# A change to a kernel

A Trainium2 kernel in raw Bass for eight cores. Each change is traced through the code before it is run; then its result is given, and at the end why.

## The inputs

From the reference program:

~~~python
D_MODEL = 1024
BATCH = 8
SEQ = 2048
DEPTH = 4
N_MIXERS = 3
N_A_LAYERS = (DEPTH + 2) // 3
N_B_LAYERS = (DEPTH + 1) // 3
N_C_LAYERS = DEPTH // 3
A_CHUNK = 128
A_GROUPS = 8
A_WIDTH = 3 * D_MODEL
A_GROUP_DIM = A_WIDTH // A_GROUPS
B_WIDTH = D_MODEL
B_WINDOWS = (2, 4, 8, 16)
B_GROUPS = len(B_WINDOWS)
B_GROUP_DIM = B_WIDTH // B_GROUPS
C_WIDTH = D_MODEL
C_KERNEL = 31
MLP_HIDDEN = 4 * D_MODEL
EPS = 1e-6
kernel_name = "interleaved_gmlp_pool_conformer_trunk"
def setup_inputs(seed: int = 0) -> dict:
    key = jax.random.key(seed)
    ks = iter(jax.random.split(key, 32))
    def nrm(shape, scale):
        return jax.random.normal(next(ks), shape, jnp.float32) * scale
    def gain(shape, noise=0.05):
        return 1.0 + nrm(shape, noise)
    na, nb, nc = N_A_LAYERS, N_B_LAYERS, N_C_LAYERS
    return {
        "x": nrm((BATCH, SEQ, D_MODEL), 1.0),
        "norm_mix": gain((DEPTH, D_MODEL)),
        "norm_mlp": gain((DEPTH, D_MODEL)),
        "norm_final": gain((D_MODEL,)),
        "a_w_in": nrm((na, D_MODEL, 2 * A_WIDTH), D_MODEL ** -0.5),
        "a_b_in": nrm((na, 2 * A_WIDTH), 0.01),
        "a_vn_g": gain((na, A_WIDTH)),
        "a_vn_b": nrm((na, A_WIDTH), 0.01),
        "a_w_s": nrm((na, A_GROUPS, A_CHUNK, A_CHUNK), A_CHUNK ** -0.5),
        "a_b_s": gain((na, A_GROUPS, A_CHUNK), 0.1),
        "a_w_out": nrm((na, A_WIDTH, D_MODEL), A_WIDTH ** -0.5),
        "b_w_in": nrm((nb, D_MODEL, B_WIDTH), D_MODEL ** -0.5),
        "b_w_grp": nrm((nb, B_GROUPS, B_GROUP_DIM, B_GROUP_DIM), B_GROUP_DIM ** -0.5),
        "b_b_grp": nrm((nb, B_GROUPS, B_GROUP_DIM), 0.01),
        "b_scale": gain((nb, B_WIDTH), 0.1),
        "b_w_out": nrm((nb, B_WIDTH, D_MODEL), B_WIDTH ** -0.5),
        "c_w_in": nrm((nc, D_MODEL, 2 * C_WIDTH), D_MODEL ** -0.5),
        "c_w_dw": nrm((nc, C_KERNEL, C_WIDTH), C_KERNEL ** -0.5),
        "c_b_dw": nrm((nc, C_WIDTH), 0.01),
        "c_ln_g": gain((nc, C_WIDTH)),
        "c_ln_b": nrm((nc, C_WIDTH), 0.01),
        "c_w_out": nrm((nc, C_WIDTH, D_MODEL), C_WIDTH ** -0.5),
        "m_w1": nrm((DEPTH, D_MODEL, MLP_HIDDEN), D_MODEL ** -0.5),
        "m_w2": nrm((DEPTH, MLP_HIDDEN, D_MODEL), MLP_HIDDEN ** -0.5),
    }
~~~

## The kernel

This version passes the check below. Parts that the changes do not touch are left out, as marked.

~~~python
import numpy as np
from contextlib import ExitStack
import concourse.bass as bass
import concourse.mybir as mybir
from concourse.bass_utils import run_bass_kernel_spmd
F32 = mybir.dt.float32
BF16 = mybir.dt.bfloat16
AF = mybir.ActivationFunctionType
ALU = mybir.AluOpType
D = 1024
KC = 8
AW = 3072
# ... lines 13 to 18 left out
NSQ = 5
# ... lines 20 to 41 left out
PCOLS, NPCOL = _pvec_layout()
# ... lines 43 to 46 left out
    pv = np.zeros((128, NPCOL), dtype=np.float32)
# ... lines 48 to 96 left out
    def up(self, sem, *keys, by=1):
        n = self.count.get(sem, 0) + by
        self.count[sem] = n
        for key in keys:
            if self.silent and key in self.at:
                raise ValueError(f"marked twice: {key}")
            self.at[key] = (sem, n)
        return self.sems[sem], by
# ... lines 105 to 112 left out
    def wait_ge(self, key):
        if key is None or self.marks.silent:
            return
        sem, n = self.marks.at[key]
        if self.seen.get(sem, 0) < n:
            self.seen[sem] = n
            self.e.wait_ge(self.marks.sems[sem], n)
class Ring:
# ... lines 121 to 127 left out
    def take(self, use, among=None):
        slot = next(s for s in self.order if among is None or s in among)
        self.order.remove(slot)
        self.order.append(slot)
        old, self.held[slot] = self.held[slot], use
# ... lines 133 to 138 stand in the diff
    return 9 * l + (1 if fb is None else 2 + fb)
def build_program():
    nc = bass.Bass("TRN2", target_bir_lowering=False)
# ... lines 142 to 161 left out
    def sb(name, shape, dt, stack=es):
        return stack.enter_context(nc.sbuf_tensor(name, list(shape), dt))
# ... lines 164 to 172 left out
    up = mark.up
    xT = sb("xT", (128, KC, S), F32)
    pv = sb("pv", (128, NPCOL), F32)
# ... lines 176 to 178 left out
    invc = sb("invc", (128, 16), F32)
    onesm = sb("onesm", (128, 128), BF16)
    epst = sb("epst", (128, 1), F32)
    ring = [sb(f"ring{i}", (128, SLOT_ELEMS), BF16) for i in range(NSLOT)]
    sqb = [sb(f"rsq{i}", (128, 512), BF16) for i in range(NSQ)]
    sdb = [sb(f"rsd{i}", (128, 512), F32) for i in range(2)]
# ... lines 185 to 194 stand in the diff
        a_wmb = sb("a_wmb", (128, 8, 128), BF16, ph)
        a_brow = sb("a_brow", (128, AW), BF16, ph)
        a_uT = sb("a_uT", (128, ACJ, 512), BF16, ph)
        a_gt = [sb(f"a_gt{i}", (128, 512), F32, ph) for i in range(2)]
        a_stats = sb("a_stats", (128, 4, 6, 6), F32, ph)
        a_mv = sb("a_mv", (128, 4, 2), F32, ph)
# ... lines 201 to 207 left out
    with ExitStack() as ph:
# ... lines 209 to 211 left out
        b_pooled = sb("b_pooled", (128, KC, 512), BF16, ph)
        b_bsp = sb("b_bsp", (128, 8), F32, ph)
        b_fx = sb("b_fx", (128, 2, 16), F32, ph)
    with ExitStack() as ph:
        c_reg = sb("c_reg", (128, 32768), BF16, ph)
        c_y = sb("c_y", (128, 2, 512), BF16, ph)
# ... lines 218 to 224 stand in the diff
    c_cT = [h[:].rearrange("p a b -> p (a b)").bitcast(F32) for h in hTp]
    bank_ring, w_ring, sq_ring, sd_ring = Ring(8), Ring(NSLOT), Ring(NSQ), Ring(2)
    def xs(kc, tt):
        return xT[:, kc, tt * 512:(tt + 1) * 512]
    def slot(r, use):
        return r.of.get(use, 0) if mark.silent else r.of[use]
    def bank(use):
        return banks[slot(bank_ring, use)]
# ... lines 233 to 238 stand in the diff
        return ("x", 7, 3, xv(l - 1, 7)) if l else None
    def pe_take(pe, use, among=None):
        i, old = bank_ring.take(use, among)
        if old is not None:
            pe.wait_ge(("drained", old))
        return banks[i]
    def pe_stat(pe, k):
        bk = pe_take(pe, ("stat", k))
        for kc in range(KC):
# ... lines 248 to 287 stand in the diff
            pe_stat(pe, ("f", 3, tt))
        elif tt < 3:
            pe_stat(pe, ("n", l + 1, tt))
    def pe_mixer_a(pe, l):
        def bias_rows():
            for vp in range(6):
                bk = pe_take(pe, ("bv", l, vp))
                pe.wait_ge(("bvr", l))
# ... lines 296 to 302 stand in the diff
                        pe.wait_ge(("wst", l))
# ... lines 304 to 310 stand in the diff
                        pe.e.matmul(bk[:], lhsT=onesf[:], rhs=a_wmf[:, half * 4:half * 4 + 4, :], start=True, stop=True).then_inc(
                            *up("banks", ("rs", l, half)))
                for c in range(4):
                    bk = pe_take(pe, ("v", l, tt, vp, c))
                    pe.wait_ge(("w", "wv", l, tt, vp))
                    pe.wait_ge(("h", l, tt, 7))
                    w = w_slot(("wv", l, tt, vp), 8)
                    for kc in range(KC):
                        mm = pe.e.matmul(bk[:], lhsT=hTp[tt % 2][:, kc, c * 128:(c + 1) * 128], rhs=w[:, kc, :], start=(kc == 0), stop=(kc == 7))
# ... lines 320 to 337 left out
        def o_part(tt):
            for dc in range(KC):
                bk = pe_take(pe, ("o", l, tt, dc))
                pe.wait_ge(("w", "wo", l, tt, dc // 2, 0))
                pe.wait_ge(("w", "wo", l, tt, dc // 2, 1))
                ws = [w_slot(("wo", l, tt, dc // 2, h), 16) for h in range(2)]
                for cj in range(ACJ):
                    pe.wait_ge(("gu", l, tt, cj))
                    mm = pe.e.matmul(bk[:], lhsT=ws[cj // 12][:, cj % 12, dc % 2 * 128:(dc % 2 + 1) * 128], rhs=a_uT[:, cj, :],
                                     start=(cj == 0), stop=(cj == 23))
                keys = [("o", l, tt, dc)] + ([("w_used", ("wo", l, tt, dc // 2, h)) for h in range(2)] if dc % 2 else [])
# ... lines 349 to 357 stand in the diff
            for cj in range(ACJ):
                u_group(tt, cj)
                if l == 0 and tt == 0 and cj == 14:
                    pe_stat(pe, ("n", l, 1))
# ... lines 362 to 368 left out
    def pe_mixer_b(pe, l):
# ... lines 370 to 392 left out
        def o_part(tt, h):
            for dc in range(4 * h, 4 * h + 4):
# ... lines 395 to 398 left out
                for kc in range(KC):
                    mm = pe.e.matmul(bk[:], lhsT=w[:, kc, dc % 4 * 128:(dc % 4 + 1) * 128], rhs=hTp[tt % 2][:, kc, :], start=(kc == 0), stop=(kc == 7))
                keys = [("bo", tt, dc)] + ([("w_used", ("bo", tt, h))] if dc % 4 == 3 else [])
                mm.then_inc(*up("banks", *keys))
        p_part(0)
        p_part(1)
        p_part(2)
        g_part(0)
# ... lines 407 to 414 stand in the diff
        def glu(tt):
            for dc in range(KC):
                for n in ("ca", "cg"):
                    bk = pe_take(pe, (n, tt, dc))
                    pe.wait_ge(("w", n, dc // 4))
                    pe.wait_ge(("h", l, tt, 7))
                    w = w_slot((n, dc // 4), 8)
                    for kc in range(KC):
                        mm = pe.e.matmul(bk[:], lhsT=w[:, kc, dc % 4 * 128:(dc % 4 + 1) * 128], rhs=hTp[tt % 2][:, kc, :], start=(kc == 0), stop=(kc == 7))
                    mm.then_inc(*up("banks", (n, tt, dc)))
        def conv(dc):
# ... lines 426 to 429 left out
            for j in range(4):
                bk = pe_take(pe, ("cv", dc, j), LOW)
                for c in range(8):
                    w0, w1 = (w_slot((n, dc % 2), 32)[:, j * 8 + c, :] for n in ("ca", "cg"))
                    pe.e.matmul(bk[:, c * 64:(c + 1) * 64], lhsT=w0, rhs=y[:, :, j * 8 + c], start=True, stop=False)
                    mm = pe.e.matmul(bk[:, c * 64 + 1:(c + 1) * 64], lhsT=w1, rhs=y[:, 0:63, j * 8 + c], start=False, stop=True)
                keys = [("w_used", (n, dc % 2)) for n in ("ca", "cg")] if j == 3 and dc > 5 else []
                mm.then_inc(*up("banks", ("cv", dc, j), *keys))
        def stat(bm, bq, tt, dc):
            for bk, n in ((bm, "cm"), (bq, "cq")):
                pe.wait_ge(("sq", (n, tt), dc))
# ... lines 441 to 456 stand in the diff
                pe.wait_ge(("z", tt, 7))
                w = w_slot(("co", dc // 4), 8)
                for kc in range(KC):
                    mm = pe.e.matmul(bk[:], lhsT=w[:, kc, dc % 4 * 128:(dc % 4 + 1) * 128], rhs=hTp[tt % 2][:, kc, :], start=(kc == 0), stop=(kc == 7))
                keys = [("co", tt, dc)] + ([("w_used", ("co", dc // 4))] if tt == 3 and dc % 4 == 3 else [])
                mm.then_inc(*up("banks", *keys))
# ... lines 463 to 465 left out
        glu(2)
        glu(3)
        held = [(pe_take(pe, ("cm", tt), HIGH), pe_take(pe, ("cq", tt), HIGH)) for tt in range(2)]
        for dc in range(KC + 2):
            if dc < KC:
                conv(dc)
# ... lines 472 to 483 stand in the diff
        pe.wait_ge(("consts",))
        for l in range(4):
            (pe_mixer_a, pe_mixer_b, pe_mixer_c)[l % 3](pe, l)
            pe_mlp(pe, l)
    def act_squares(act, k, tt, v):
        for kc in range(KC):
            i, old = sq_ring.take((k, kc))
            if old is not None:
                act.wait_ge(("sq_taken", *old))
            act.wait_ge(("x", kc, tt, v))
            act.e.activation(out=sqb[i][:], in_=xs(kc, tt), func=AF.Square).then_inc(*up("squares", ("sq", k, kc)))
    def act_inv(act, k, dst, free):
        act.wait_ge(("stat", k))
        act.wait_ge(free)
        act.e.activation(out=dst, in_=bank(("stat", k))[:], func=AF.Ln, bias=epst[:, 0:1], scale=1.0).then_inc(
            *up("log", ("log", k), ("drained", ("stat", k))))
        act.wait_ge(("log", k))
        act.e.activation(out=dst, in_=dst, func=AF.Exp, scale=-0.5).then_inc(*up("inv", ("inv", k)))
# ... lines 502 to 504 left out
    def act_norm(act, k, tt, v):
        act_squares(act, k, tt, v)
        act_norm_inv(act, k)
    def act_after(act, l, tt):
        if l == 3:
# ... lines 510 to 538 stand in the diff
                    act.wait_ge(("vb", l, tt, vp, c))
                    act.wait_ge(("s", l, tt - 1, 23) if tt else before(l, False))
                    act.e.activation(out=a_v[:, c, vp * 512:(vp + 1) * 512], in_=bank(("v", l, tt, vp, c))[:], func=AF.Gelu_apprx_tanh).then_inc(
                        *up("gelu_v", ("gv", l, tt, vp, c), ("drained", ("v", l, tt, vp, c))))
        def v_root(tt):
            act.wait_ge(("aggr", l, tt))
            act.e.activation(out=a_sdv[:], in_=a_mv[:, :, 1], func=AF.Sqrt, bias=epst[:, 0:1], scale=1.0).then_inc(*up("v_root", ("v_root", l, tt)))
        def u_group(tt, cj):
            act.wait_ge(("u", l, tt, cj))
            act.wait_ge(("o", l, tt - 1, 7) if tt else ("S", l))
# ... lines 549 to 561 stand in the diff
            for cj in range(ACJ):
                u_group(tt, cj)
                if l == 0 and tt == 0 and cj == 10:
                    act_norm(act, ("n", l, 1), 1, 0)
            if tt + 1 < NT:
                v_part(tt + 1)
# ... lines 568 to 573 stand in the diff
            for dc in range(KC):
                act.wait_ge(("p", tt, dc))
                act.wait_ge(("pooled", tt - 2, 0) if tt > 1 else before(l, False))
                act.wait_ge(("halo", tt - 1) if tt > 1 else None)
                act.e.activation(out=b_pext[tt % 2][:, dc, 16:528], in_=bank(("p", tt, dc))[:], func=AF.Copy).then_inc(
                    *up("p", ("pext", tt, dc), ("drained", ("p", tt, dc))))
        def y_part(tt):
            for g in (3, 2, 1, 0):
                for ec in range(2):
                    oc = 2 * g + ec
                    act.wait_ge(("g", tt, g, ec))
                    act.wait_ge(("bsp",))
                    act.wait_ge(("bo", tt - 2, 7) if tt > 1 else ("p", tt + 2, 7))
                    keys = [("y2", tt, g)] if ec else []
                    act.e.activation(out=hTp[tt % 2][:, oc, :], in_=bank(("g", tt, g, ec))[:], func=AF.Identity, bias=b_bsp[:, oc:oc + 1],
                                     scale=pv[:, bs + oc:bs + oc + 1]).then_inc(*up("grp", ("drained", ("g", tt, g, ec)), *keys))
        act_norm(act, ("n", l, 3), 3, xv(l - 1, 7))
        p_part(0)
        p_part(1)
# ... lines 593 to 600 stand in the diff
            for dc in range(KC):
                act.wait_ge(("cg", tt, dc))
                act.wait_ge(("glu", tt, dc - 2) if dc > 1 else ("glu", tt - 1, dc + 6) if tt else before(l, False))
                act.e.activation(out=c_sg[dc % 2][:], in_=bank(("cg", tt, dc))[:], func=AF.Sigmoid).then_inc(
                    *up("sig", ("sig", tt, dc), ("drained", ("cg", tt, dc))))
        def evict(dc):
            for j in (0, 1):
                act.wait_ge(("cv", dc, j))
                act.wait_ge(("acc", dc - 2) if dc > 1 else ("cg", 2 + dc, 7))
                act.e.activation(out=c_cT[dc % 2].rearrange("p (b c) -> p c b", c=32)[:, j * 8:(j + 1) * 8, :],
                                 in_=bank(("cv", dc, j))[:].rearrange("p (c b) -> p c b", b=64), func=AF.Copy).then_inc(
                    *up("conv", ("cT", dc, j), ("drained", ("cv", dc, j))))
        def stat(tt, dc):
            for n, func in (("cm", AF.Identity), ("cq", AF.Square)):
# ... lines 615 to 621 stand in the diff
            act.wait_ge(("cent", tt - 2, 7) if tt > 1 else ("sd_used", ("n", l, 3)))
            act.e.activation(out=c_mean[tt % 2][:], in_=bank(("cm", tt))[:], func=AF.Copy).then_inc(*up("mean", ("drained", ("cm", tt))))
# ... lines 624 to 632 stand in the diff
            act.e.activation(out=hTp[tt % 2][:, dc, :], in_=c_nr[dc % 2][:], func=AF.Silu, bias=pv[:, lb + dc:lb + dc + 1], scale=pv[:, lg + dc:lg + dc + 1]).then_inc(
                *up("z", ("z", tt, dc)))
        glu(0)
        act_norm(act, ("n", l, 3), 3, xv(l - 1, 7))
        glu(1)
        glu(2)
        glu(3)
        for dc in range(KC + 1):
            if dc < KC:
                evict(dc)
            if dc > 0:
                for tt in range(2):
                    stat(tt, dc - 1)
# ... lines 646 to 658 stand in the diff
        for l in range(4):
            (act_mixer_a, act_mixer_b, act_mixer_c)[l % 3](act, l)
            act_mlp(act, l)
    def dve_norm(dve, k, l, tt, v, dst, free):
        sd = sdb[slot(sd_ring, k)]
        g = PCOLS[f"norm_mix{l}"]
        dve.wait_ge(("inv", k))
        dve.wait_ge(("pv",))
        dve.wait_ge(free)
        for kc in range(KC):
            dve.wait_ge(("x", kc, tt, v))
            keys = [("h", l, tt, kc)] + ([("sd_used", k)] if kc == 7 else [])
            dve.e.scalar_tensor_tensor(out=dst[:, kc, :], in0=xs(kc, tt), scalar=pv[:, g + kc:g + kc + 1], in1=sd[:], op0=ALU.mult, op1=ALU.mult).then_inc(
                *up("h", *keys))
    def dve_add(dve, use, dc, tt, v):
        dve.wait_ge(use)
        dve.wait_ge(("x", dc, tt, v - 1))
        dve.e.tensor_tensor(out=xs(dc, tt), in0=bank(use)[:], in1=xs(dc, tt), op=ALU.add).then_inc(
            *up("x_sum", ("x", dc, tt, v), ("drained", use)))
# ... lines 678 to 684 stand in the diff
        g = PCOLS["norm_final"]
        dve.wait_ge(("inv", k))
        for kc in range(KC):
            dve.wait_ge(("x", kc, tt, xv(3, 7)))
# ... lines 689 to 735 stand in the diff
                        g = cj // 3
                        dve.wait_ge(("rs", l, g // 4))
                        keys = {11: [("drained", ("rs", l, 0))], 23: [("drained", ("rs", l, 1)), ("S", l)]}.get(cj, [])
                        dve.e.scalar_tensor_tensor(out=a_S[:, cj, :], in0=bank(("rs", l, g // 4))[:, g % 4 * 128:(g % 4 + 1) * 128],
                                                   scalar=pv[:, vb + cj:vb + cj + 1], in1=a_bsb[:, g, :], op0=ALU.mult, op1=ALU.add).then_inc(
                            *up("gain_bias", *keys))
                for c in range(4):
                    bk = bank(("v", l, tt, vp, c))
                    dve.wait_ge(("v", l, tt, vp, c))
                    dve.wait_ge(("brow", l, vp))
# ... lines 746 to 776 left out
        v0 = 0 if l == 0 else xv(l - 1, 7)
# ... lines 778 to 781 left out
        for tt in range(NT):
            for cj in range(ACJ):
                s_group(tt, cj)
                if l == 0 and tt == 0 and cj == 12:
                    dve_norm(dve, ("n", l, 1), l, 1, v0, hTp[1], None)
            if tt + 1 < NT:
                v_part(tt + 1)
# ... lines 789 to 794 stand in the diff
        bg, bs = PCOLS["b_bgrp"], PCOLS["b_scale"]
        v0 = xv(l - 1, 7)
# ... lines 797 to 842 left out
        dve_norm(dve, ("n", l, 3), l, 3, v0, hTp[1], ("p", 1, 7))
        for i in range(8):
            piece(1, i)
        for tt in range(NT):
            for i in range(8):
# ... lines 848 to 865 stand in the diff
                dve.e.memset(w_slot((n, i), 32).rearrange("p a b -> p (a b)").bitcast(F32), 0.0).then_inc(*up("clear", ("clear", n, i)))
        def spread(dc, q):
            lo, hi = 32 * q, 32 * q + 32
            for part, n in enumerate(("ca", "cg")):
                dve.wait_ge(("toep", dc))
                dve.wait_ge(("clear", n, dc % 2))
                dve.wait_ge(("cv", dc - 2, 3) if dc > 1 else None)
                src = w_slot(("toep", dc), 4)[lo:hi, 2 * (dc % 2) + part, :].rearrange("p (c t) -> p c t", t=32)
                keys = [("spread", dc, q)] if part else []
                dve.e.tensor_copy(out=w_slot((n, dc % 2), 32)[lo:hi, :, lo:hi], in_=src).then_inc(*up("spread", *keys))
        def evict(dc):
            for j in (2, 3):
                dve.wait_ge(("cv", dc, j))
                dve.e.tensor_copy(out=c_cT[dc % 2].rearrange("p (b c) -> p c b", c=32)[:, j * 8:(j + 1) * 8, :],
                                  in_=bank(("cv", dc, j))[:].rearrange("p (c b) -> p c b", b=64)).then_inc(
# ... lines 881 to 887 stand in the diff
            dve.wait_ge(("z", tt - 1, 6) if tt else None)
# ... lines 889 to 903 stand in the diff
            dve.e.tensor_tensor(out=nr[:], in0=nr[:], in1=c_rs[tt % 2], op=ALU.mult).then_inc(*up("cent", ("nr", tt, dc)))
        def back(tt):
# ... lines 906 to 921 stand in the diff
                spread(dc + 2, 2)
# ... lines 923 to 932 stand in the diff
        for l in range(4):
            (dve_mixer_a, dve_mixer_b, dve_mixer_c)[l % 3](dve, l)
            dve_mlp(dve, l)
    def load(pool, use, src):
        i, old = w_ring.take(use)
        if old is not None:
            pool.wait_ge(("w_used", old))
        pool.e.dma_start(out=ring[i][:, 0:src.shape[-1]], in_=src, max_dma_last_dim=8192).then_inc(*up("w_in%d" % i, ("w", *use), by=16))
    def pool_mlp(pool, l):
        for fb in range(8):
# ... lines 943 to 957 left out
        for tt in range(NT):
# ... lines 959 to 978 left out
        for tt in range(NT):
# ... lines 980 to 989 left out
        for dc in range(KC):
# ... lines 991 to 996 left out
        def spread(dc, q):
            lo, hi = 32 * q, 32 * q + 32
            for part, n in enumerate(("ca", "cg")):
                pool.wait_ge(("toep", dc))
                pool.wait_ge(("clear", n, dc % 2))
                pool.wait_ge(("cv", dc - 2, 3) if dc > 1 else None)
                src = w_slot(("toep", dc), 4)[lo:hi, 2 * (dc % 2) + part, :].rearrange("p (c t) -> p c t", t=32)
                keys = ([("spread", dc, q)] + ([("w_used", ("toep", 0))] if dc == 7 else [])) if part else []
                if q == 0:
                    keys = keys[:1]
                pool.e.tensor_copy(out=w_slot((n, dc % 2), 32)[lo:hi, :, lo:hi], in_=src).then_inc(*up("spread_p", *keys))
        toep(0)
        toep(1)
        for dc in range(KC):
# ... lines 1011 to 1054 left out
        for tt in range(NT):
# ... lines 1056 to 1059 left out
        for tt in range(NT):
# ... lines 1061 to 1092 left out
~~~

## The check

Each version is built for the chip and then run in the instruction-level simulator with its race detector on. The run must end, and the outputs must be finite and agree with the reference within bounds. A version can fail by a data race, a semaphore race, a deadlock, NaN or inf, wrong values, a read of memory that it has not written, or a refusal by the build. The simulator fills memory that was never written with NaN and refuses most reads of bytes that still belong to an earlier tile. The race detector takes semaphore waits and drains, with what follows from them, as order. Queue order serves between TensorE's matmuls and transposes, except in the row-tile case below; on another engine it does not order a compute instruction's write after an earlier compute instruction's read, whatever the distance. It also counts as data races, when nothing orders them, two engines on one PSUM bank and 32-partition quadrant, reads included; two matmuls from different row tiles of one tiling mode into one bank and quadrant; and two Pool instructions in which different Q7 cores both read or both write the same 16 partitions, the cores being counted from each operand's start partition. A wait on an engine's compute instruction covers its earlier compute instructions. Most reads of SBUF or PSUM bytes last written under another tensor's name are refused, padding included.

## Change 1, to the kernel above

~~~diff
--- before.py
+++ after.py
@@ -133,6 +133,7 @@
         self.of[use] = slot
         return slot, old
 NT = 4
+UNITS = [(2 * q + e, 2 * p + j) for q in range(4) for p in range(2) for e in range(2) for j in range(2)]
 S = 512 * NT
 PHASES = ("a0", "m0", "b1", "m1", "c2", "m2", "a3", "m3")
 def xv(l, fb=None):
@@ -185,10 +186,12 @@
     hTp = [sb(f"hTp{i}", (128, KC, 512), BF16) for i in range(2)]
     banks = [es.enter_context(nc.psum_tensor(f"bank{i}", [128, 512], F32)) for i in range(8)]
     with ExitStack() as ph:
-        h_all = hTp + [sb(f"m_hT{i}", (128, KC, 512), BF16, ph) for i in (2, 3)]
+        m_rs01 = sb("m_rs01", (128, 2, 512), F32, ph)
         m_aT = [sb(f"m_aT{i}", (128, 4, 512), BF16, ph) for i in range(2)]
         m_rl = [sb(f"m_rl{i}", (128, 512), F32, ph) for i in range(2)]
-        m_rstd = sb("m_rstd", (128, NT, 512), F32, ph)
+        h_all = [sb(f"m_hT{i}", (128, KC, 512), BF16, ph) for i in range(2)] + hTp
+        m_rs23 = sb("m_rs23", (128, 2, 512), F32, ph)
+    m_rstd = [m_rs01[:, 0, :], m_rs01[:, 1, :], m_rs23[:, 0, :], m_rs23[:, 1, :]]
     with ExitStack() as ph:
         a_S = sb("a_S", (128, ACJ, 128), F32, ph)
         a_v = sb("a_v", (128, 4, AW), BF16, ph)
@@ -218,7 +221,9 @@
         c_sg = [sb(f"c_sg{i}", (128, 512), F32, ph) for i in range(2)]
         c_rs1 = sb("c_rs1", (128, 512), F32, ph)
     c_yT = [c_reg[:, 16384 + dc * 2048:16384 + (dc + 1) * 2048].rearrange("p (b c) -> p b c", c=32) for dc in range(KC)]
-    c_acc = [c_reg[:, dc * 4096:(dc + 1) * 4096].bitcast(F32) for dc in range(KC)]
+    c_regf = c_reg[:].bitcast(F32)
+    c_low = c_regf[:, 0:8192].rearrange("p (t c s) -> p t c s", t=2, c=KC)
+    c_up = c_regf[:, 8192:16384].rearrange("p (c t s) -> p c t s", c=KC, t=2)
     c_rs = [c_y[:].rearrange("p a b -> p (a b)").bitcast(F32), c_rs1[:]]
     c_mean = [sdb[0], sdb[1]]
     c_nr = c_sg
@@ -233,6 +238,10 @@
     def w_slot(use, a):
         s = ring[slot(w_ring, use)]
         return s[:].rearrange("p (a b) -> p a b", a=a)
+    def c_acc(dc, tt):
+        return c_low[:, tt, dc, :] if tt < 2 else c_up[:, dc, tt - 2, :]
+    def mlp_free(l):
+        return {0: ("s", l, 3, 23), 1: ("pooled", 3, 0), 2: ("cent", 1, 7)}[l % 3]
     def before(l, mlp):
         if mlp:
             return ("x", 7, 3, xv(l))
@@ -248,40 +257,44 @@
             pe.wait_ge(("sq", k, kc))
             keys = [("sq_taken", k, kc)] + ([("stat", k)] if kc == 7 else [])
             pe.e.matmul(bk[:], lhsT=onesm[:], rhs=sqb[slot(sq_ring, (k, kc))][:], start=(kc == 0), stop=(kc == 7)).then_inc(*up("stat_mm", *keys))
+    def pe_w1(pe, l, i):
+        fb, tt = UNITS[i]
+        for fc in range(4):
+            bk = pe_take(pe, ("w1", l, i, fc))
+            pe.wait_ge(("w", "w1", l, fb))
+            pe.wait_ge(("mh", l, tt, 7))
+            w = w_slot(("w1", l, fb), 8)
+            for kc in range(KC):
+                mm = pe.e.matmul(bk[:], lhsT=w[:, kc, fc * 128:(fc + 1) * 128], rhs=h_all[tt][:, kc, :],
+                                 start=(kc == 0), stop=(kc == 7))
+            keys = [("w1", l, i, fc)] + ([("w_used", ("w1", l, fb))] if tt == 3 and fc == 3 else [])
+            mm.then_inc(*up("banks", *keys))
+    def pe_w2(pe, l, i):
+        fb, tt = UNITS[i]
+        for dc in range(KC):
+            bk = pe_take(pe, ("w2", l, i, dc))
+            pe.wait_ge(("w", "w2", l, fb))
+            pe.wait_ge(("aT", l, i, 3))
+            w = w_slot(("w2", l, fb), 4)
+            for fc in range(4):
+                mm = pe.e.matmul(bk[:], lhsT=w[:, fc, dc * 128:(dc + 1) * 128], rhs=m_aT[i % 2][:, fc, :],
+                                 start=(fc == 0), stop=(fc == 3))
+            keys = [("w2", l, i, dc)] + ([("w_used", ("w2", l, fb))] if tt == 3 and dc == 7 else [])
+            mm.then_inc(*up("banks", *keys))
+            if i == 31 and dc == 5:
+                pe_after(pe, l, 2)
     def pe_mlp(pe, l):
-        def w1(i):
-            fb, tt = divmod(i, NT)
-            if fb == 0:
-                pe_stat(pe, ("m", l, tt))
-            for fc in range(4):
-                bk = pe_take(pe, ("w1", l, i, fc))
-                pe.wait_ge(("w", "w1", l, fb))
-                pe.wait_ge(("mh", l, tt, 7))
-                w = w_slot(("w1", l, fb), 8)
-                for kc in range(KC):
-                    mm = pe.e.matmul(bk[:], lhsT=w[:, kc, fc * 128:(fc + 1) * 128], rhs=h_all[tt][:, kc, :],
-                                     start=(kc == 0), stop=(kc == 7))
-                keys = [("w1", l, i, fc)] + ([("w_used", ("w1", l, fb))] if tt == 3 and fc == 3 else [])
-                mm.then_inc(*up("banks", *keys))
-        def w2(i):
-            fb, tt = divmod(i, NT)
-            for dc in range(KC):
-                bk = pe_take(pe, ("w2", l, i, dc))
-                pe.wait_ge(("w", "w2", l, fb))
-                pe.wait_ge(("aT", l, i, 3))
-                w = w_slot(("w2", l, fb), 4)
-                for fc in range(4):
-                    mm = pe.e.matmul(bk[:], lhsT=w[:, fc, dc * 128:(dc + 1) * 128], rhs=m_aT[i % 2][:, fc, :],
-                                     start=(fc == 0), stop=(fc == 3))
-                keys = [("w2", l, i, dc)] + ([("w_used", ("w2", l, fb))] if tt == 3 and dc == 7 else [])
-                mm.then_inc(*up("banks", *keys))
-        w1(0)
+        first = 2 if l == 2 else 0
+        if first == 0:
+            pe_w1(pe, l, 0)
         for i in range(32):
-            if i + 1 < 32:
-                w1(i + 1)
-            if i > 28:
-                pe_after(pe, l, i - 29)
-            w2(i)
+            if first <= i + 1 < 32:
+                pe_w1(pe, l, i + 1)
+            if i in (1, 2):
+                pe_stat(pe, ("m", l, i + 1))
+            if i in (28, 29):
+                pe_after(pe, l, i - 28)
+            pe_w2(pe, l, i)
         pe_after(pe, l, 3)
     def pe_after(pe, l, tt):
         if l == 3:
@@ -296,7 +309,7 @@
                 pe.e.matmul(bk[:], lhsT=onesm[0:1, :], rhs=a_bvr[:, vp * 512:(vp + 1) * 512], start=True, stop=True).then_inc(*up("banks", ("bv", l, vp)))
         def v_part(tt):
             for vp in range(6):
-                if tt == 0 and vp == 2:
+                if tt == 0 and vp == 3:
                     for half in range(2):
                         bk = pe_take(pe, ("tr", l, half))
                         pe.wait_ge(("consts",))
@@ -304,7 +317,7 @@
                         for j in range(4):
                             tr = pe.e.transpose(out=bk[:, j * 128:(j + 1) * 128], in_=a_wst[:, half * 4 + j, :], identity=ident[:])
                         tr.then_inc(*up("banks", ("tr", l, half)))
-                if tt == 0 and vp == 4:
+                if tt == 0 and vp == 5:
                     for half in range(2):
                         bk = pe_take(pe, ("rs", l, half))
                         pe.wait_ge(("wmf", l, 1))
@@ -349,9 +362,11 @@
                 mm.then_inc(*up("banks", *keys))
                 if dc == 1 and tt + 2 < NT and (l == 0 or tt):
                     pe_stat(pe, ("n", l, tt + 2))
-        bias_rows()
+                if tt == 3 and dc in (1, 3):
+                    pe_stat(pe, ("m", l, dc // 2))
         if l == 0:
             pe_stat(pe, ("n", l, 0))
+        bias_rows()
         v_part(0)
         for tt in range(NT):
             lag = 2 if tt else 8
@@ -407,8 +422,12 @@
         p_part(3)
         for tt in range(NT):
             o_part(tt, 0)
+            if tt == 2:
+                pe_stat(pe, ("m", l, 0))
             if tt + 1 < NT:
                 g_part(tt + 1)
+            if tt == 3:
+                pe_stat(pe, ("m", l, 1))
             o_part(tt, 1)
     LOW, HIGH = (0, 1, 2, 3), (4, 5, 6, 7)
     def pe_mixer_c(pe, l):
@@ -441,16 +460,20 @@
                 keys = [("sq_taken", (n, tt), dc)] + ([(n, tt)] if dc == 7 else [])
                 pe.e.matmul(bk[:], lhsT=onesm[:], rhs=sqb[slot(sq_ring, ((n, tt), dc))][:], start=(dc == 0), stop=(dc == 7)).then_inc(
                     *up("stat_mm", *keys))
-        def back0():
-            bks = [pe_take(pe, ("co", 0, dc)) for dc in range(KC)]
+        def back01(tt):
+            bks = [pe_take(pe, ("co", tt, dc)) for dc in range(KC)]
             for kc in range(KC):
-                pe.wait_ge(("z", 0, kc))
+                pe.wait_ge(("z", tt, kc))
                 for dc in range(KC):
                     pe.wait_ge(("w", "co", dc // 4))
                     w = w_slot(("co", dc // 4), 8)
-                    mm = pe.e.matmul(bks[dc][:], lhsT=w[:, kc, dc % 4 * 128:(dc % 4 + 1) * 128], rhs=hTp[0][:, kc, :], start=(kc == 0), stop=(kc == 7))
+                    mm = pe.e.matmul(bks[dc][:], lhsT=w[:, kc, dc % 4 * 128:(dc % 4 + 1) * 128], rhs=hTp[tt][:, kc, :], start=(kc == 0), stop=(kc == 7))
                     if kc == 7:
-                        mm.then_inc(*up("banks", ("co", 0, dc)))
+                        mm.then_inc(*up("banks", ("co", tt, dc)))
+        def moments(tt):
+            bm, bq = pe_take(pe, ("cm", tt)), pe_take(pe, ("cq", tt))
+            for dc in range(KC):
+                stat(bm, bq, tt, dc)
         def back(tt):
             for dc in range(KC):
                 bk = pe_take(pe, ("co", tt, dc))
@@ -472,12 +495,15 @@
             if dc > 1:
                 for tt in range(2):
                     stat(*held[tt], tt, dc - 2)
-        back0()
-        for tt in (2, 3):
-            bm, bq = pe_take(pe, ("cm", tt)), pe_take(pe, ("cq", tt))
-            for dc in range(KC):
-                stat(bm, bq, tt, dc)
-            back(tt - 1)
+        back01(0)
+        moments(2)
+        back01(1)
+        pe_stat(pe, ("m", l, 0))
+        moments(3)
+        pe_w1(pe, l, 0)
+        back(2)
+        pe_stat(pe, ("m", l, 1))
+        pe_w1(pe, l, 1)
         back(3)
     def pe_program(e):
         pe = Engine(e, mark)
@@ -510,29 +536,33 @@
             act_norm(act, ("f", 3, tt), tt, xv(3, 7))
         elif tt < 3:
             act_norm(act, ("n", l + 1, tt), tt, xv(l, 7))
+    def act_prep(act, l, tt):
+        act_squares(act, ("m", l, tt), tt, xv(l))
+        act_inv(act, ("m", l, tt), m_rstd[tt], mlp_free(l) if tt < 2 else ("cent", 3, 7) if l == 2 else None)
+    def act_w1(act, l, i):
+        for fc in range(4):
+            act.wait_ge(("rl", l, i, fc))
+            act.wait_ge(("w2", l, i - 2, 7) if i > 1 else None)
+            act.e.activation(out=m_aT[i % 2][:, fc, :], in_=m_rl[fc % 2][:], func=AF.Square).then_inc(*up("hidden", ("aT", l, i, fc)))
     def act_mlp(act, l):
-        def w1(i):
-            fb, tt = divmod(i, NT)
-            if fb == 0:
-                act_squares(act, ("m", l, tt), tt, xv(l))
-                act_inv(act, ("m", l, tt), m_rstd[:, tt, :], before(l, True))
-            for fc in range(4):
-                act.wait_ge(("rl", l, i, fc))
-                act.wait_ge(("w2", l, i - 2, 7) if i > 1 else before(l, True))
-                act.e.activation(out=m_aT[i % 2][:, fc, :], in_=m_rl[fc % 2][:], func=AF.Square).then_inc(*up("hidden", ("aT", l, i, fc)))
-        w1(0)
+        first = 2 if l == 2 else 0
+        if first == 0:
+            act_w1(act, l, 0)
         for i in range(32):
-            if i + 1 < 32:
-                w1(i + 1)
-            if i > 28:
-                act_after(act, l, i - 29)
+            if first <= i + 1 < 32:
+                act_w1(act, l, i + 1)
+            if i in (1, 2):
+                act_prep(act, l, i + 1)
+            if i in (28, 29):
+                act_after(act, l, i - 28)
+        act_after(act, l, 2)
         act_after(act, l, 3)
     def act_mixer_a(act, l):
         ia = l // 3
         bu = PCOLS[f"a_bu{ia}"]
         def v_part(tt):
             for vp in range(6):
-                if tt == 0 and vp == 2:
+                if tt == 0 and vp == 3:
                     act.wait_ge(("wmf", l, 1))
                     act.e.activation(out=a_wmb[:], in_=a_wmf, func=AF.Copy).then_inc(*up("wmb", ("wmb", l)))
                 for c in range(4):
@@ -549,13 +579,13 @@
             act.wait_ge(("wmb", l))
             act.e.activation(out=a_uT[:, cj, :], in_=bank(("u", l, tt, cj))[:], func=AF.Gelu_apprx_tanh, bias=pv[:, bu + cj:bu + cj + 1], scale=1.0).then_inc(
                 *up("gelu_u", ("gelu", l, tt, cj), ("drained", ("u", l, tt, cj))))
+        if l == 0:
+            act_norm(act, ("n", l, 0), 0, 0)
         for vp in range(6):
             act.wait_ge(("bv", l, vp))
             act.e.activation(out=a_brow[:, vp * 512:(vp + 1) * 512], in_=bank(("bv", l, vp))[:], func=AF.Copy, scale=float(D)).then_inc(
                 *up("brow", ("brow", l, vp), ("drained", ("bv", l, vp))))
-        if l == 0:
-            act_norm(act, ("n", l, 0), 0, 0)
-            act.wait_ge(("pv",))
+        act.wait_ge(("pv",))
         v_part(0)
         v_root(0)
         for tt in range(NT):
@@ -568,6 +598,9 @@
                 v_root(tt + 1)
             if tt + 2 < NT and (l == 0 or tt):
                 act_norm(act, ("n", l, tt + 2), tt + 2, 0 if l == 0 else xv(l - 1, 7))
+        act.wait_ge(("gate", l, 3, 23))
+        act_prep(act, l, 0)
+        act_prep(act, l, 1)
     def act_mixer_b(act, l):
         bs = PCOLS["b_scale"]
         def p_part(tt):
@@ -593,8 +626,11 @@
         p_part(2)
         y_part(0)
         p_part(3)
-        for tt in range(1, NT):
-            y_part(tt)
+        y_part(1)
+        y_part(2)
+        act_prep(act, l, 0)
+        y_part(3)
+        act_prep(act, l, 1)
     def act_mixer_c(act, l):
         bd, lg, lb = PCOLS["c_bdw"], PCOLS["c_lng"], PCOLS["c_lnb"]
         def glu(tt):
@@ -615,7 +651,7 @@
                 i, old = sq_ring.take(((n, tt), dc))
                 act.wait_ge(("sq_taken", *old))
                 act.wait_ge(("acc", dc))
-                act.e.activation(out=sqb[i][:], in_=c_acc[dc][:, tt * 512:(tt + 1) * 512], func=func, bias=pv[:, bd + dc:bd + dc + 1], scale=1.0).then_inc(
+                act.e.activation(out=sqb[i][:], in_=c_acc(dc, tt), func=func, bias=pv[:, bd + dc:bd + dc + 1], scale=1.0).then_inc(
                     *up("squares", ("sq", (n, tt), dc)))
         def moments(tt):
             act.wait_ge(("cm", tt))
@@ -624,9 +660,11 @@
             act.wait_ge(("cq", tt))
             act.wait_ge(("nr", tt - 2, 7) if tt > 1 else ("yT", 3, 7))
             act.e.activation(out=c_rs[tt % 2], in_=bank(("cq", tt))[:], func=AF.Copy).then_inc(*up("mean", ("mean", tt), ("drained", ("cq", tt))))
-        def ln_root(tt):
+        def ln_inv(tt):
             act.wait_ge(("var", tt))
-            act.e.activation(out=c_rs[tt % 2], in_=c_rs[tt % 2], func=AF.Sqrt, bias=epst[:, 0:1], scale=1.0).then_inc(*up("inv_root", ("c_root", tt)))
+            act.e.activation(out=c_rs[tt % 2], in_=c_rs[tt % 2], func=AF.Ln, bias=epst[:, 0:1], scale=1.0).then_inc(*up("log", ("c_log", tt)))
+            act.wait_ge(("c_log", tt))
+            act.e.activation(out=c_rs[tt % 2], in_=c_rs[tt % 2], func=AF.Exp, scale=-0.5).then_inc(*up("cinv", ("cinv", tt)))
         def ln_chunk(tt, dc):
             act.wait_ge(("nr", tt, dc))
             act.wait_ge(("co", tt - 2, 7) if tt > 1 else ("acc", 7))
@@ -646,13 +684,20 @@
         moments(0)
         moments(1)
         for tt in range(NT):
-            ln_root(tt)
+            ln_inv(tt)
             for dc in range(KC):
                 ln_chunk(tt, dc)
                 if tt in (1, 2):
                     stat(tt + 1, dc)
+                if tt == 3 and dc == 3:
+                    act_prep(act, l, 1)
             if tt in (1, 2):
                 moments(tt + 1)
+            if tt == 1:
+                act_prep(act, l, 0)
+            if tt == 2:
+                act_w1(act, l, 0)
+        act_w1(act, l, 1)
     def act_program(e):
         act = Engine(e, mark)
         act.wait_ge(("consts",))
@@ -678,7 +723,7 @@
     def dve_after(dve, l, tt):
         if l < 3:
             if tt < 2:
-                dve_norm(dve, ("n", l + 1, tt), l + 1, tt, xv(l, 7), hTp[tt], ("w1", l, 28 + tt, 3))
+                dve_norm(dve, ("n", l + 1, tt), l + 1, tt, xv(l, 7), hTp[tt], ("w1", l, 30 + tt, 3))
             return
         k = ("f", 3, tt)
         sd = sdb[slot(sd_ring, k)]
@@ -689,47 +734,50 @@
             keys = [("y", kc, tt)] + ([("sd_used", k)] if kc == 7 else [])
             dve.e.scalar_tensor_tensor(out=xs(kc, tt), in0=xs(kc, tt), scalar=pv[:, g + kc:g + kc + 1], in1=sd[:], op0=ALU.mult, op1=ALU.mult).then_inc(
                 *up("scaled", *keys))
+    def dve_prep(dve, l, tt):
+        g = PCOLS[f"norm_mlp{l}"]
+        dve.wait_ge(mlp_free(l) if tt < 2 else None)
+        dve.wait_ge(("x", 7, tt, xv(l)))
+        for kc in range(KC):
+            dve.e.tensor_scalar(out=h_all[tt][:, kc, :], in0=xs(kc, tt), scalar1=pv[:, g + kc:g + kc + 1], scalar2=None, op0=ALU.mult).then_inc(
+                *up("mh", ("mh", l, tt, kc)))
+    def dve_w1(dve, l, i):
+        fb, tt = UNITS[i]
+        for fc in range(4):
+            dve.wait_ge(("w1", l, i, fc))
+            dve.wait_ge(("inv", ("m", l, tt)))
+            dve.wait_ge(("aT", l, i, fc - 2) if fc > 1 else ("aT", l, i - 1, fc + 2) if i else mlp_free(l))
+            dve.e.scalar_tensor_tensor(out=m_rl[fc % 2][:], in0=bank(("w1", l, i, fc))[:], scalar=0.0, in1=m_rstd[tt], op0=ALU.max, op1=ALU.mult).then_inc(
+                *up("relu", ("rl", l, i, fc), ("drained", ("w1", l, i, fc))))
     def dve_mlp(dve, l):
-        g = PCOLS[f"norm_mlp{l}"]
-        def w1(i):
-            fb, tt = divmod(i, NT)
-            if fb == 0:
-                dve.wait_ge(before(l, True))
-                for kc in range(KC):
-                    dve.wait_ge(("x", kc, tt, xv(l)))
-                    dve.e.tensor_scalar(out=h_all[tt][:, kc, :], in0=xs(kc, tt), scalar1=pv[:, g + kc:g + kc + 1], scalar2=None, op0=ALU.mult).then_inc(
-                        *up("mh", ("mh", l, tt, kc)))
-            for fc in range(4):
-                dve.wait_ge(("w1", l, i, fc))
-                dve.wait_ge(("inv", ("m", l, tt)))
-                dve.wait_ge(("aT", l, i, fc - 2) if fc > 1 else ("aT", l, i - 1, fc + 2) if i else before(l, True))
-                dve.e.scalar_tensor_tensor(out=m_rl[fc % 2][:], in0=bank(("w1", l, i, fc))[:], scalar=0.0, in1=m_rstd[:, tt, :], op0=ALU.max, op1=ALU.mult).then_inc(
-                    *up("relu", ("rl", l, i, fc), ("drained", ("w1", l, i, fc))))
-        def w2(i):
-            fb, tt = divmod(i, NT)
+        first = 2 if l == 2 else 0
+        if first == 0:
+            dve_w1(dve, l, 0)
+        for i in range(32):
+            fb, tt = UNITS[i]
+            if first <= i + 1 < 32:
+                dve_w1(dve, l, i + 1)
+            if i in (1, 2):
+                dve_prep(dve, l, i + 1)
+            if i in (30, 31):
+                dve_after(dve, l, i - 30)
             for dc in range(KC):
                 dve_add(dve, ("w2", l, i, dc), dc, tt, xv(l, fb))
-        w1(0)
-        for i in range(32):
-            if i + 1 < 32:
-                w1(i + 1)
-            if i > 28:
-                dve_after(dve, l, i - 29)
-            w2(i)
+        dve_after(dve, l, 2)
         dve_after(dve, l, 3)
     def dve_mixer_a(dve, l):
         ia = l // 3
         vg, vb = PCOLS[f"a_vng{ia}"], PCOLS[f"a_vnb{ia}"]
         def v_part(tt):
             for vp in range(6):
-                if tt == 0 and vp == 2:
+                if tt == 0 and vp == 3:
                     dve.wait_ge(("consts",))
                     for half in range(2):
                         dve.wait_ge(("tr", l, half))
                         dve.e.tensor_tensor(out=a_wmf[:, half * 4:half * 4 + 4, :], in0=bank(("tr", l, half))[:].rearrange("p (a b) -> p a b", a=4),
                                             in1=cmask[:].unsqueeze(1).broadcast_to([128, 4, 128]), op=ALU.mult).then_inc(
                             *up("masked", ("wmf", l, half), ("drained", ("tr", l, half))))
-                if tt == 0 and vp == 4:
+                if tt == 0 and vp == 5:
                     dve.wait_ge(("bsb", l))
                     dve.wait_ge(("pv",))
                     for cj in range(ACJ):
@@ -789,6 +837,10 @@
                 v_norm(tt + 1)
             if tt + 2 < NT:
                 dve_norm(dve, ("n", l, tt + 2), l, tt + 2, v0, hTp[tt % 2], ("u", l, tt, 23))
+            if tt == 3:
+                dve.wait_ge(("gate", l, 3, 23))
+                dve_prep(dve, l, 0)
+                dve_prep(dve, l, 1)
             for dc in range(KC):
                 dve_add(dve, ("o", l, tt, dc), dc, tt, xv(l))
     def dve_mixer_b(dve, l):
@@ -848,18 +900,19 @@
                 if tt + 2 < NT:
                     piece(tt + 2, i)
                 dve_add(dve, ("bo", tt, i), i, tt, xv(l))
+            if tt in (1, 2):
+                dve_prep(dve, l, tt - 1)
     def dve_mixer_c(dve, l):
         bd = PCOLS["c_bdw"]
         v0 = xv(l - 1, 7)
-        def glu(tt):
-            for dc in range(KC):
-                dve.wait_ge(("ca", tt, dc))
-                dve.wait_ge(("sig", tt, dc))
-                dve.wait_ge(("yT", tt, dc - 2) if dc > 1 else ("yT", tt - 1, dc + 6) if tt else None)
-                dve.e.tensor_tensor(out=c_y[:, dc % 2, :], in0=bank(("ca", tt, dc))[:], in1=c_sg[dc % 2][:], op=ALU.mult).then_inc(
-                    *up("glu", ("glu", tt, dc), ("drained", ("ca", tt, dc))))
-                dve.wait_ge(("glu", tt, dc))
-                dve.e.transpose(out=c_yT[dc][:, tt * 16:(tt + 1) * 16, :].rearrange("p b c -> p (b c)"), in_=c_y[:, dc % 2, :]).then_inc(*up("yT", ("yT", tt, dc)))
+        def glu(tt, dc):
+            dve.wait_ge(("ca", tt, dc))
+            dve.wait_ge(("sig", tt, dc))
+            dve.wait_ge(("yT", tt, dc - 2) if dc > 1 else ("yT", tt - 1, dc + 6) if tt else None)
+            dve.e.tensor_tensor(out=c_y[:, dc % 2, :], in0=bank(("ca", tt, dc))[:], in1=c_sg[dc % 2][:], op=ALU.mult).then_inc(
+                *up("glu", ("glu", tt, dc), ("drained", ("ca", tt, dc))))
+            dve.wait_ge(("glu", tt, dc))
+            dve.e.transpose(out=c_yT[dc][:, tt * 16:(tt + 1) * 16, :].rearrange("p b c -> p (b c)"), in_=c_y[:, dc % 2, :]).then_inc(*up("yT", ("yT", tt, dc)))
         def clear(i):
             dve.wait_ge(("cg", 3, 3 + 4 * i))
             for n in ("ca", "cg"):
@@ -881,7 +934,8 @@
                     *up("conv2", ("cT", dc, j), ("drained", ("cv", dc, j))))
             dve.wait_ge(("cT", dc, 1))
             dve.wait_ge(("cT", dc, 3))
-            dve.e.transpose(out=c_acc[dc], in_=c_cT[dc % 2]).then_inc(*up("acc", ("acc", dc)))
+            dve.e.transpose(out=c_low[:, :, dc, :], in_=c_cT[dc % 2][:, 0:1024]).then_inc(*up("acc"))
+            dve.e.transpose(out=c_up[:, dc, :, :].rearrange("p t s -> p (t s)"), in_=c_cT[dc % 2][:, 1024:2048]).then_inc(*up("acc", ("acc", dc)))
         def ln_head(tt):
             rs, tmp = c_rs[tt % 2], c_nr[0]
             dve.wait_ge(("mean", tt))
@@ -889,15 +943,13 @@
             dve.e.tensor_tensor(out=tmp[:], in0=c_mean[tt % 2][:], in1=c_mean[tt % 2][:], op=ALU.mult).then_inc(*up("var", ("mm", tt)))
             dve.wait_ge(("mm", tt))
             dve.e.tensor_tensor(out=rs, in0=rs, in1=tmp[:], op=ALU.subtract).then_inc(*up("var", ("var", tt)))
-            dve.wait_ge(("c_root", tt))
-            dve.e.reciprocal(out=rs, in_=rs).then_inc(*up("cinv", ("cinv", tt)))
         def ln_chunk(tt, dc):
             nr = c_nr[dc % 2]
             dve.wait_ge(("acc", dc))
             dve.wait_ge(("mean", tt))
             dve.wait_ge(("var", tt))
             dve.wait_ge(("z", tt, dc - 2) if dc > 1 else ("z", tt - 1, dc + 6) if tt else None)
-            dve.e.scalar_tensor_tensor(out=nr[:], in0=c_acc[dc][:, tt * 512:(tt + 1) * 512], scalar=pv[:, bd + dc:bd + dc + 1], in1=c_mean[tt % 2][:],
+            dve.e.scalar_tensor_tensor(out=nr[:], in0=c_acc(dc, tt), scalar=pv[:, bd + dc:bd + dc + 1], in1=c_mean[tt % 2][:],
                                        op0=ALU.add, op1=ALU.subtract).then_inc(*up("cent", ("cent", tt, dc)))
             dve.wait_ge(("cent", tt, dc))
             dve.wait_ge(("cinv", tt))
@@ -906,16 +958,19 @@
             for dc in range(KC):
                 dve_add(dve, ("co", tt, dc), dc, tt, xv(l))
         dve.wait_ge(before(l, False))
-        glu(0)
-        dve_norm(dve, ("n", l, 2), l, 2, v0, hTp[0], ("cg", 0, 7))
-        glu(1)
-        dve_norm(dve, ("n", l, 3), l, 3, v0, hTp[1], ("cg", 1, 7))
-        glu(2)
-        glu(3)
-        for i in range(2):
-            clear(i)
-            spread(i, 2)
-            spread(i, 3)
+        for tt in range(NT):
+            for dc in range(KC):
+                glu(tt, dc)
+                if tt == 3 and dc == 4:
+                    clear(0)
+                if tt == 3 and dc == 6:
+                    spread(0, 2)
+                    spread(0, 3)
+            if tt < 2:
+                dve_norm(dve, ("n", l, tt + 2), l, tt + 2, v0, hTp[tt], ("cg", tt, 7))
+        clear(1)
+        spread(1, 2)
+        spread(1, 3)
         for dc in range(KC):
             evict(dc)
             if dc + 2 < KC:
@@ -923,10 +978,17 @@
                 spread(dc + 2, 3)
         for tt in range(NT):
             ln_head(tt)
-            if tt:
-                back(tt - 1)
             for dc in range(KC):
                 ln_chunk(tt, dc)
+                if tt in (1, 3) and dc == 3:
+                    back(tt - 1)
+            if tt == 1:
+                dve_prep(dve, l, 0)
+                back(1)
+            if tt == 2:
+                dve_w1(dve, l, 0)
+                dve_prep(dve, l, 1)
+        dve_w1(dve, l, 1)
         back(3)
     def dve_program(e):
         dve = Engine(e, mark)
~~~

### Trace

1. Hunks in order.
   - UNITS lists (fb, tt) pairs.
   - The m-phase buffers are reordered, and h_all becomes two own tiles plus hTp.
   - c_acc is split into c_low and c_up; mlp_free is added.
   - PE: pe_w1 and pe_w2 become free functions, stats ("m",l,0/1) move into the mixers, tr/rs move to vp 3/5, bias_rows goes after the first stat, and mixer C's tail becomes back01/moments.
   - ACT: act_prep and act_w1 are moved likewise; ln_inv uses Ln/Exp for "cinv".
   - DVE: dve_prep and dve_w1 are moved, the free wait becomes 30+tt, glu goes per dc with an early clear, there are two transposes into "acc", and back() is interleaved.

2. UNITS. i=0..7 gives (0,0),(0,1),(1,0),(1,1),(0,2),(0,3),(1,2),(1,3); i=24..31 gives (6,0),(6,1),(7,0),(7,1),(6,2),(6,3),(7,2),(7,3). For each fb the last tt is 3, so `w_used` under `tt == 3` still marks the last use. Versions xv(l,fb) rise by one per tt in this order, so dve_add's `v - 1` exists. Four weight slots (w1, w2 for two fbs) are live at once. NSLOT is left out, but mixer C alone holds ca and cg in two halves plus toep, so four exist.

3. m-phase bytes per partition: m_rs01 0-4096, m_aT 4096-12288, m_rl 12288-16384, m_hT 16384-32768, m_rs23 32768-36864. The old set was 16384 larger, so space shrinks.

4. Mixer A overlay. a_S is 0-12288 and a_v is 12288-36864. Can m_rs01 be written while a_S is read? ACT first executes `act.wait_ge(("gate", l, 3, 23))`, and act_inv also waits mlp_free = ("s",l,3,23). DVE waits both before `dve_prep`. a_v's PE readers end at s(3,23). The line marking "gate" is left out. m_aT and m_rl are written later behind the same waits, and so is m_rs23.

5. A's stat schedule. PE reaches ("m",l,0) after o(3,1) and ("m",l,1) after o(3,3). ACT squares need x of tt 0 and 1, added earlier by DVE. DVE preps, then adds o(3,dc), freeing banks. No cycle.
   tr at vp 3, rs at vp 5, the wmb copy and a_S's writing all move together on three engines; u_group still waits ("S",l). The stat/bias swap is mirrored by ACT's norm before brow.

6. Mixer B. pooled(3,0) comes from piece(3,i) in DVE's tt=1 loop, before `dve_prep(dve, l, tt - 1)`. PE order is o(2,0), stat m0, g(3), o(2,1), o(3,0), stat m1. ACT order is y(2), prep 0, y(3), prep 1. g(3)'s banks come from o(2,0), stat m0 and older ones, drained by DVE adds and by act_inv; it matches. Does m_hT overlap b_pooled, which PE may still read in g(3)? The sizes at lines 209-211 are left out, so this place cannot be decided. m_rs23 is written only after y(3) has waited on every g(3).

7. Mixer C layout. c_low is bytes 0-32768: tt 0 at 0-16384, tt 1 at 16384-32768. c_up[dc] starts at 32768+4096·dc, 4096 bytes, exactly c_yT[dc]. Could acc(dc) overwrite y that conv still reads? DVE's evict waits ("cv",dc,2) and ("cv",dc,3), so conv(dc) is finished. For dc=0 and dc=7 the range touches only its own yT.
   The time halves are right: c_cT columns 0-1023 are tt 0 and 1, laid at c_low[t,dc]. The first transpose's output is [128,2,512] against an input of [128,1024]. Element counts agree, and 512 is a whole number of 32-blocks. The Trainium skill gives DVE transposes 32×32 blocks and says nothing of operand ranks, so some risk of a refusal stays.

8. C overlay. m_rs01, m_aT and m_rl lie in tt 0's acc, m_hT in tt 1's, m_rs23 in c_up[0]. mlp_free = ("cent",1,7) ends DVE's reads of tt 0 and 1. ACT's own stat reads ended before cq(0) and cq(1), which moments waited for, and DVE's ("mean",1) carries that across. m_rs23 waits ("cent",3,7). Each overlay has its wait.

9. C's deadlock trace, start.
   - back01(0) takes 8 banks: LOW drained by evicts, HIGH by ACT's moments 0 and 1.
   - PE moments(2) needs two co(0) banks, drained by DVE back(0) after ln_chunk(1,3). That chunk needs z(1,1), so ACT must pass stat(2,0): two squares in a five-slot ring whose old uses PE has consumed.
   - stat(2,2)'s second square needs cm's first consumption, which follows back(0). It flows.

10. Continuing.
   - ACT moments(2) drains cm2/cq2, so back01(1) gets its banks.
   - DVE does prep 0, then back(1), draining co(1,·).
   - PE stat m0 takes co(1,0)'s bank; ACT prep 0 completes.
   - PE moments(3) follows ACT's stat(3,dc) in tt=2.
   - pe_w1(0) uses co(1,3..6). dve_w1(0) and act_w1(0) both sit after the tt=2 chunks, so they pair.
   - back(2) takes co(1,7), m0, cm3, cq3 and the four w1 banks, all drained.
   - Stat m1 needs co(2,0), drained by back(2) at tt=3, dc=3. ACT enters prep 1 after ln_chunk(3,3), enough for DVE to pass that point.
   - pe_w1(1) uses co(2,1..4). back(3) needs the w1(1) banks, which dve_w1(1) drains before DVE's back(3). No cycle.

11. MLP loop. With first=2 for l=2, i=0 issues only w2(0); the others issue w1(0) first. Prep(2) at i=1 writes hTp[0], after DVE has waited for mixer co/bo/o(3,7), the last readers. Unit 4 (tt 2) is issued at i=3, after it. DVE's add to x after ACT's squares is ordered by ("inv",("m",l,tt)); after dve_prep's own read, by mh, w1, rl, aT, w2.

12. MLP tail. hTp[0] is h_all[2], last read by w1 of unit 30; hTp[1] by unit 31. The new wait `("w1", l, 30 + tt, 3)` fits. x of tt 0 and 1 is final at units 26 and 27, before PE's stats at 28 and 29. Inside unit 31 after dc 5, stat 2 takes a bank drained by unit 30's adds; sd slot reuse needs DVE's i=30 norm, which does not wait on it. before(l,False) names x of tt 3, unit 31, the last add.

13. ln_inv. Ln then Exp in place on ACT with `act.wait_ge(("c_log", tt))` between; DVE multiplies after ("cinv",tt). Exp(-0.5·ln(var+eps)) is the reciprocal root. "cinv" is now raised by ACT alone.

14. clear(0) at tt=3, dc 4 waits ("cg",3,3), after the last reads of the dc 0-3 weights; spread(0,·) waits for its clear. It closes.

15. Weighing. No ordering fault was found. Two doubts remain: the unequal ranks of the acc transpose (a refusal), and B's unseen sizes (a race). The riskiest new access is c_up[dc] over c_yT[dc], closed by DVE's `dve.wait_ge(("cv", dc, j))`. The forecast is a pass.

Verdict before the run: it passes the check (chance of passing: 77 in 100).

### Result

The version passed the check. It also gave the right result on a Trainium2 chip.

## Why change 1 passed

A near version deadlocked:

~~~text
DeadlockException: Deadlock detected!
simulate(): machine quiescent with 5 timeline(s) still parked — deadlock:
  Core 0: DVE waits for ACT, ACT waits for PE, PE waits for DVE.
  Core 0: DVE is stuck at I-7802 (EventSemaphore, just before kernel.py:955): cinv (Sem157) is 2 and must be >= 3. ACT I-2539 (Activation, kernel.py:667) would add 1, but comes 16 instructions after I-2523, where ACT is stuck; 1 more instruction would add to it.
[cut]
~~~

From that version to this one:

~~~diff
--- before.py
+++ after.py
@@ -690,4 +690,6 @@
                 if tt in (1, 2):
                     stat(tt + 1, dc)
+                if tt == 3 and dc == 3:
+                    act_prep(act, l, 1)
             if tt in (1, 2):
                 moments(tt + 1)
@@ -696,5 +698,4 @@
             if tt == 2:
                 act_w1(act, l, 0)
-                act_prep(act, l, 1)
         act_w1(act, l, 1)
     def act_program(e):
@@ -980,8 +981,9 @@
             for dc in range(KC):
                 ln_chunk(tt, dc)
-                if tt and dc == 3:
+                if tt in (1, 3) and dc == 3:
                     back(tt - 1)
             if tt == 1:
                 dve_prep(dve, l, 0)
+                back(1)
             if tt == 2:
                 dve_w1(dve, l, 0)
~~~

The riskiest place is mixer C's tail, where three queues share eight banks. On PE, `back01(1)` takes all eight, so `pe_stat(pe, ("m", l, 0))` needs the bank of `("co", 1, 0)`, freed by DVE's `back(1)`. ACT runs `act_prep(act, l, 0)` before `ln_inv(2)`, and its last three squares (`NSQ = 5`, so the sixth reuses the first one's slot) and its Ln need that stat.

The near version ran `back(1)` after `ln_chunk(2, 3)`, but `ln_chunk(2, 0)` already waits `("cinv", 2)`. The cycle is DVE on ACT's third cinv, ACT on PE's stat, PE on DVE's drain. The message agrees: cinv is 2 and must be 3, and ACT is stuck 16 instructions before its increment. The printed part names neither ACT's wait nor PE's. Counted back through the code, 16 instructions before that Exp is the sixth square's `sq_taken` wait; PE's is the `drained` wait in `pe_take`.

Here `back(1)` follows `dve_prep(dve, l, 0)`, before chunk (2, 0), and waits, apart from DVE's own earlier adds to x, only for `("co", 1, dc)`, which PE issues before the stat.

Stat 1 repeats the pattern with the bank of `("co", 2, 0)`, freed by `back(2)` after `ln_chunk(3, 3)`. ACT's prep 1 ahead of `ln_inv(3)` would close a second cycle (not run); it now follows `ln_chunk(3, 3)`. The rule comes from the code: each engine runs its queue in order, and a bank is retaken only after its `drained` mark.

The trace in hindsight. Step 10 decided it: "DVE does prep 0, then back(1), draining co(1,·)", with prep 1 placed after ln_chunk(3,3); these are exactly the near version's differing lines.

Step 3 is false in "the old set was 16384 larger, so space shrinks": old is 16384 + 8192 + 4096 + 8192 = 36864 bytes, and new is also 36864.

Step 11 is false in calling o(3,7) among "the last readers" of hTp: o reads `rhs=a_uT`; in mixer A the v and u matmuls, earlier on PE, read hTp.

Steps 2, 4 and 6 lean on left-out lines (NSLOT, "gate", b_pooled's overlap). The pass settles, for the simulator, the transpose's ranks and that overlap; the chip run gave the right result.

To carry over. When a later phase's work is moved into an earlier phase's tail, list for each bank taken there whose drain frees it, and check on every engine's queue that this drain does not stand behind a wait the taker's result must release.
